# A change to a kernel

A Trainium2 kernel in raw Bass. Each change is traced through the code before it is run; then its result is given, and at the end why.

## The inputs

From the reference program:

~~~python
D_MODEL = 2048
BATCH = 1
SEQ = 256
DEPTH = 2
N_MIXERS = 3
EPS = 1e-6
SB_HEADS = 16
SB_HEAD_DIM = D_MODEL // SB_HEADS
SB_BLOCK = 128
GM_WIDTH = D_MODEL
GM_GROUPS = 16
GM_GROUP_DIM = GM_WIDTH // GM_GROUPS
GM_CHUNK = 128
RET_HEADS = 8
RET_QK_DIM = D_MODEL // RET_HEADS
RET_V_DIM = 2 * D_MODEL // RET_HEADS
RET_CHUNK = 128
ROPE_BASE = 10000.0
D_FF = -(-8 * D_MODEL // (3 * 256)) * 256
kernel_name = "hybrid_sb_gmlp_retention_trunk"
_drawn_inputs = setup_inputs
def setup_inputs(seed: int = 0) -> dict:
    key = jax.random.key(seed)
    ks = jax.random.split(key, 20)
    D, f32 = D_MODEL, jnp.float32
    n_sb = len(range(0, DEPTH, N_MIXERS))
    n_gm = len(range(1, DEPTH, N_MIXERS))
    n_ret = len(range(2, DEPTH, N_MIXERS))
    def w(k, shape, fan_in):
        return jax.random.normal(k, shape, f32) * (fan_in ** -0.5)
    def gain(k, shape):
        return 1.0 + 0.02 * jax.random.normal(k, shape, f32)
    return {
        "x": jax.random.normal(ks[0], (BATCH, SEQ, D), f32),
        "sb_norm": gain(ks[1], (n_sb, D)),
        "sb_w_qkv": w(ks[2], (n_sb, D, 3 * D), D),
        "sb_w_o": w(ks[3], (n_sb, D, D), D),
        "gm_norm": gain(ks[4], (n_gm, D)),
        "gm_w_in": w(ks[5], (n_gm, D, 2 * GM_WIDTH), D),
        "gm_v_norm": gain(ks[6], (n_gm, GM_WIDTH)),
        "gm_w_s": w(ks[7], (n_gm, GM_GROUPS, GM_CHUNK, GM_CHUNK), GM_CHUNK),
        "gm_b_s": 1.0 + 0.1 * jax.random.normal(ks[8], (n_gm, GM_GROUPS, GM_CHUNK), f32),
        "gm_w_o": w(ks[9], (n_gm, GM_WIDTH, D), GM_WIDTH),
        "ret_norm": gain(ks[10], (n_ret, D)),
        "ret_w_qkvg": w(ks[11], (n_ret, D, 6 * D), D),
        "ret_gn": gain(ks[12], (n_ret, 2 * D)),
        "ret_w_o": w(ks[13], (n_ret, 2 * D, D), 2 * D),
        "ffn_norm": gain(ks[14], (DEPTH, D)),
        "ffn_w_gate_up": w(ks[15], (DEPTH, D, 2 * D_FF), D),
        "ffn_w_down": w(ks[16], (DEPTH, D_FF, D), D_FF),
        "final_norm": gain(ks[17], (D,)),
    }
def setup_inputs(seed=0):
    import zlib
    import numpy as np
    out = dict(_drawn_inputs(seed))
    spreads = {}
    factors = {'sb_norm': 3.363,
     'gm_norm': 4.231,
     'gm_v_norm': 24.365,
     'ffn_norm': 3.083,
     'final_norm': 7.972,
     'gm_b_s': 2.741}
    for name, (base, spread) in spreads.items():
        noise = np.random.default_rng([zlib.crc32(name.encode()), seed]).standard_normal(out[name].shape)
        drawn = base * np.exp(spread * noise) if base else spread * noise
        out[name] = __import__('jax').numpy.asarray(drawn.astype(out[name].dtype))
    for name, factor in factors.items():
        out[name] = (out[name] * factor).astype(out[name].dtype)
    return out
~~~

## The kernel

This version passes the check below. Parts that the changes do not touch are left out, as marked.

~~~python
import concourse.bass as bass
from concourse import mybir
from contextlib import ExitStack
def hybrid_trunk(nc, x, sb_norm, sb_w_qkv, sb_w_o, gm_norm, gm_w_in, gm_v_norm, gm_w_s, gm_b_s, gm_w_o,
                 ffn_norm, ffn_w_gate_up, ffn_w_down, final_norm, out):
    f32 = mybir.dt.float32
    f32r = mybir.dt.float32r
    bf16 = mybir.dt.bfloat16
    ALU = mybir.AluOpType
    ACT = mybir.ActivationFunctionType
    AX = mybir.AxisListType
    P = 128
    Q = 32
    S, D = x.shape
    RT = S // P
    F = ffn_w_down.shape[1]
    CH = 512
    KD = D // P
    KF = F // P
    ND = D // CH
    NF = F // CH
    TC = CH // P
    HEADS, DH = 16, D // 16
    HG = TC
    EPS = 1e-6
    SB_SCALE = float(DH) ** -0.5
    RING = 4
    LEAD = 3
    KP = 2
    PD = KD // KP
    PF = KF // KP
    assert PD % RING == 0 and 2 * PF % RING == 0
    AT_QKV = 0
    AT_SBO = AT_QKV + 3 * ND * PD
    AT_UP = [AT_SBO + ND * PD, 0]
    AT_DOWN = [AT_UP[0] + 2 * NF * PD, 0]
    AT_GMI = AT_DOWN[0] + ND * PF
    AT_GMO = AT_GMI + 2 * ND * PD
    AT_UP[1] = AT_GMO + ND * PD
    AT_DOWN[1] = AT_UP[1] + 2 * NF * PD
    PIECES = AT_DOWN[1] + ND * PF
    SBO_PAIR = [(c, p) for ps in (range(PD - TC // KP), range(PD - TC // KP, PD)) for c in range(2) for p in ps]
    def half(v):
        return v % 2
    ctx = ExitStack()
    with ctx:
        def sb(name, shape, dt=f32):
            return ctx.enter_context(nc.sbuf_tensor(name, shape, dt))
        def sem(name):
            return ctx.enter_context(nc.semaphore(name))
        h = sb("h", [P, RT, D])
        xT = sb("xT", [P, KD, 2, S], f32r)
        xT_hi, xT_lo = xT[:, :, 0], xT[:, :, 1]
        raw = sb("raw", [P, RING, KP, CH])
        w_hi = sb("w_hi", [P, RING, KP, CH], f32r)
        w_lo = sb("w_lo", [P, RING, KP, CH], f32r)
# ... lines 57 to 64 left out
        cols = sb("cols", [P, 5 * KD])
# ... lines 66 to 77 left out
        HB = KF * S * 4
        def at(name, offset, shape, dt=f32):
            return nc.alloc_sbuf_tensor_at(name, shape, dt, offset=R0 + offset)
# ... lines 81 to 83 left out
        FREE = KD * S * 4
        CB = RT * CH * 4
# ... lines 86 to 93 left out
        ZW = 3 * P
        ZB = ZW * 4
# ... lines 96 to 103 left out
        ws_raw = at("ws_raw", FREE, [P, KD, P])
        u_s = at("u_s", FREE + KD * P * 4, [P, RT, CH])
        ws_cur = at("ws_cur", FREE + KD * P * 4 + CB, [P, TC, P])
        acc = ctx.enter_context(nc.psum_tensor("acc", [P, 2 * RT * CH], f32))
        tp = [ctx.enter_context(nc.psum_tensor(f"tp{i}", [P, TC * S], f32)) for i in range(2)]
        raw_loaded = [sem(f"raw_loaded{i}") for i in range(RING)]
        hi_ready, lo_ready, used = sem("hi_ready"), sem("lo_ready"), sem("used")
        consts_filled, consts_ready = sem("consts_filled"), sem("consts_ready")
        first_loaded, rows_loaded = sem("first_loaded"), sem("rows_loaded")
        rows_turned, cols_ready = sem("rows_turned"), sem("cols_ready")
        x_loaded = [sem(f"x_loaded{c}") for c in range(ND)]
        x0_rest_loaded, w0_half_loaded = sem("x0_rest_loaded"), sem("w0_half_loaded")
        w0_half_hi, w0_half_lo, warm_filled = sem("w0_half_hi"), sem("w0_half_lo"), sem("warm_filled")
        n_turned = [sem(f"n{m}_turned") for m in range(4)]
        n_hi = [sem(f"n{m}_hi") for m in range(4)]
        n_lo = [sem(f"n{m}_lo") for m in range(4)]
        n_sq = [sem(f"n{m}_sq") for m in range(5)]
        n_step, n_total, n_rstd = ({m: sem(f"n{m}_{what}") for m in (0, 1, 2, 3, 5)}
                                   for what in ("step", "total", "rstd"))
        q_out, k_out, v_high, v_out = sem("q_out"), sem("k_out"), sem("v_high"), sem("v_out")
        qk_turned, qkT_high, qkT_ready = sem("qk_turned"), sem("qkT_high"), sem("qkT_ready")
        z_ready, sig_ready = sem("z_ready"), sem("sig_ready")
        scan_ready, prod_ready, prob_ready = sem("scan_ready"), sem("prod_ready"), sem("prob_ready")
        pT_turned, pT_high, pT_ready = sem("pT_turned"), sem("pT_high"), sem("pT_ready")
        o_ready, o_hi, o_lo = sem("o_ready"), sem("o_hi"), sem("o_lo")
# ... lines 129 to 144 left out
        block = ctx.enter_context(nc.Block())
        def fills(base, it, per, p):
            return base // RING + it * (per // RING) + p // RING + 1
        def acc_at(chunk, rt):
            return acc[:, bass.ds(half(chunk) * (RT * CH) + rt * CH, CH)]
        def acc_both(chunk):
            return acc[:, bass.ds(half(chunk) * (RT * CH), RT * CH)].rearrange("p (r n) -> p r n", r=RT)
        def tile(t, k):
            return t[:, bass.ds(k, 1), :].rearrange("p k t -> p (k t)")
        @block.sync
        def _(sp):
            def load_x(cs, done):
                sp.dma_start(h[:, :, cs], x[:, cs].rearrange("(r p) n -> p r n", p=P)).then_inc(done, 16)
            def load(base, it, per, p, src, k0):
                if not (base == 0 and isinstance(it, int) and it == 0 and p < RING):
                    sp.wait_ge(lo_ready, base + it * per + p - RING + 1)
                sp.dma_start(raw[:, p % RING], src[:, k0:k0 + KP, :]).then_inc(raw_loaded[p % RING], 16)
            qkv = sb_w_qkv[0].rearrange("(k p) n -> p k n", p=P)
            def qkv_body(j, first):
                for sec in range(3):
                    src = qkv[:, :, bass.ds(j * CH + sec * D, CH)]
                    for p in range(PD):
                        if first and sec == 0 and p == 0:
                            load_x(slice(0, CH // 2), x_loaded[0])
                            sp.dma_start(raw[:, 0, 0:KP // 2], src[:, 0:KP // 2, :]).then_inc(w0_half_loaded, 16)
                            sp.dma_start(raw[:, 0, KP // 2:KP], src[:, KP // 2:KP, :]).then_inc(raw_loaded[0], 16)
                            load_x(slice(CH // 2, CH), x0_rest_loaded)
                            continue
                        if first and sec == 0 and 2 <= p < ND + 1:
                            load_x(slice((p - 1) * CH, p * CH), x_loaded[p - 1])
                        load(AT_QKV, j, 3 * PD, sec * PD + p, src, p * KP)
            def square(base, w, first=0):
                src = w.rearrange("(k p) n -> p k n", p=P)
                with sp.Fori(first, w.shape[1] // CH) as c:
                    for p in range(PD):
                        load(base, c, PD, p, src[:, :, bass.ds(c * CH, CH)], p * KP)
            def ffn(layer):
                up = ffn_w_gate_up[layer].rearrange("(k p) n -> p k n", p=P)
                with sp.Fori(0, NF) as i:
                    for sec in range(2):
                        src = up[:, :, bass.ds(i * CH + sec * F, CH)]
                        for p in range(PD):
                            load(AT_UP[layer], i, 2 * PD, sec * PD + p, src, p * KP)
                down = ffn_w_down[layer].rearrange("(k p) n -> p k n", p=P)
                with sp.Fori(0, ND // 2) as i:
                    for cc in range(2):
                        src = down[:, :, bass.ds(i * (2 * CH) + cc * CH, CH)]
                        for p in range(PF):
                            load(AT_DOWN[layer], i, 2 * PF, cc * PF + p, src, p * KP)
            qkv_body(0, True)
            with sp.Fori(1, ND) as j:
                qkv_body(j, False)
            w_o = sb_w_o[0].rearrange("(k p) n -> p k n", p=P)
            for s, (c, p) in enumerate(SBO_PAIR):
                load(AT_SBO, 0, 2 * PD, s, w_o[:, :, c * CH:(c + 1) * CH], p * KP)
            square(AT_SBO, sb_w_o[0], 2)
            ffn(0)
            w_in = gm_w_in[0].rearrange("(k p) n -> p k n", p=P)
            for sec in range(2):
                with sp.Fori(0, ND) as c:
                    for p in range(PD):
                        load(AT_GMI + sec * ND * PD, c, PD, p, w_in[:, :, bass.ds(c * CH + (1 - sec) * D, CH)], p * KP)
            square(AT_GMO, gm_w_o[0])
            ffn(1)
            o = out.rearrange("(r p) n -> p r n", p=P)
            for done, r, cs in ((out_r0, 0, slice(0, D)), (out_dve, 1, slice(0, D // 2)),
                                (out_act, 1, slice(D // 2, D))):
                sp.wait_ge(done, 1)
                sp.dma_start(o[:, r, cs], h[:, r, cs]).then_inc(stored, 16)
            sp.wait_ge(stored, 16 * 3)
        @block.gpsimd
        def _(pool):
            for t, v in ((ident[:, :], 0.0), (below[:, :], 1.0), (upto[:, :], 1.0), (stop[:, :], 1.0),
                         (minus_half[:, :], -0.5), (left[:, ZW:ZW + 2], 1.0)):
                nc.gpsimd.memset(t, v).then_inc(consts_filled, 1)
            pool.wait_ge(consts_filled, 6)
            def select(t, op, fill, base, pattern, mul):
                return nc.gpsimd.affine_select(out=t, in_=t, compare_op=op, fill=fill, base=base, pattern=pattern,
                                               channel_multiplier=mul)
            select(ident[:, :], ALU.not_equal, 1.0, 0, [[-1, P]], 1).then_inc(consts_ready, 1)
            select(below[:, :], ALU.is_gt, 0.0, 0, [[-1, P]], 1).then_inc(consts_ready, 1)
            select(upto[:, :], ALU.is_ge, 0.0, 0, [[1, P]], -1).then_inc(consts_ready, 1)
            select(stop[:, 0:P], ALU.is_ge, 0.0, 0, [[1, P]], -1).then_inc(consts_ready, 1)
            select(stop[:, P:3 * P], ALU.is_ge, 0.0, -P, [[1, 2 * P]], -1).then_inc(consts_ready, 1)
            for m, src in enumerate((ffn_norm[0], gm_norm[0], ffn_norm[1])):
                nc.gpsimd.dma_start(rows[m * KD:(m + 1) * KD, :],
                                    src.rearrange("(k p) -> k p", p=P)).then_inc(rows_loaded, 16)
            nc.gpsimd.dma_start(rows[3 * KD:4 * KD, :], gm_b_s[0]).then_inc(rows_loaded, 16)
            def power(m):
                pool.wait_ge(n_total[m], 1)
                nc.gpsimd.tensor_tensor(out=rstd[:, m, :], in0=total[:, m, :], in1=minus_half[:, :],
                                        op=ALU.pow).then_inc(n_rstd[m], 1)
            power(0)
            nc.gpsimd.dma_start(gain_bc[:, :], gm_v_norm[0:1, :].to_broadcast([P, D])).then_inc(vgain_loaded, 16)
            power(1)
            pool.wait_ge(used, AT_GMI)
            nc.gpsimd.dma_start(ws_raw[:, :, :], gm_w_s[0].rearrange("g t s -> t g s")).then_inc(ws_loaded, 16)
            power(2)
            power(5)
            pool.wait_ge(vn_ready, RT)
            nc.gpsimd.dma_start(gain_bc[:, :], final_norm[0:1, :].to_broadcast([P, D])).then_inc(fgain_loaded, 16)
            power(3)
            for r in range(RT):
                pool.wait_ge(total_r[r], 1)
                nc.gpsimd.tensor_tensor(out=rstd[:, 4, r:r + 1], in0=total[:, 4, r:r + 1],
                                        in1=minus_half[:, r:r + 1], op=ALU.pow).then_inc(rstd_r[r], 1)
        @block.scalar
        def _(act):
            act.dma_start(rows_first[:, :], sb_norm[0].rearrange("(k p) -> k p", p=P)).then_inc(first_loaded, 16)
            def split(base, it, per, p):
                act.wait_ge(raw_loaded[p % RING], 16 * fills(base, it, per, p))
                if not (base == 0 and isinstance(it, int) and it == 0 and p < RING):
                    act.wait_ge(used, base + it * per + p - RING + 1)
                nc.scalar.activation(w_hi[:, p % RING], raw[:, p % RING], ACT.Copy).then_inc(hi_ready, 1)
            def ahead(base, it, per, p):
                if not (base == AT_DOWN[1] and isinstance(it, int) and base + it * per + p + LEAD >= PIECES):
                    split(base, it, per, p + LEAD)
            def turned_gained(m, c, seen):
                act.wait_ge(n_turned[m], seen)
                for k in range(TC):
                    last = nc.scalar.activation(tile(xT_hi, c * TC + k),
                                                tp[0 if m or half(c) == 0 else 1][:, k * S:(k + 1) * S], ACT.Copy,
                                                scale=cols[:, bass.ds(c * TC + (m * KD + k), 1)])
                last.then_inc(n_hi[m], 1)
            def x_pair_gained(u, seen):
                act.wait_ge(n_turned[0], seen)
                for k in (2 * u, 2 * u + 1):
                    last = nc.scalar.activation(tile(xT_hi, k), tp[half(k // TC)][:, (k % TC) * S:(k % TC + 1) * S],
                                                ACT.Copy, scale=cols[:, k:k + 1])
                last.then_inc(n_hi[0], 1)
            def squares(m, c, src):
                for r in range(RT):
                    last = nc.scalar.activation(junk[:, r], src[:, r], ACT.Square,
                                                accum_out=sumsq[:, m, r, bass.ds(c, 1)])
                last.then_inc(n_sq[m], 1)
            def norm_chunk(m, c):
                turned_gained(m, c, c + 1)
                nc.scalar.activation(h[:, :, bass.ds(c * CH, CH)], res[:, :, :], ACT.Copy)
                squares(m, c, res)
            def q_or_k(j, sec, dst, done, t_end):
                act.wait_ge(used, AT_QKV + j * (3 * PD) + t_end)
                for r in range(RT):
                    last = nc.scalar.activation(dst[:, r], acc_at(j * 3 + sec, r), ACT.Copy, scale=rstd[:, 0, r:r + 1])
                last.then_inc(done, 1)
            def qkT_highs(g, second):
                act.wait_ge(qk_turned, g * 2 + (1 + second))
                dst = kT_hi if second else qT_hi
                nc.scalar.activation(dst[:, :, :], tp[second][:, :].rearrange("p (h t) -> p h t", h=HG),
                                     ACT.Copy).then_inc(qkT_high, 1)
            def v_highs(j):
                act.wait_ge(used, AT_QKV + j * (3 * PD) + 3 * PD)
                for r in range(RT):
                    last = nc.scalar.activation(v_hi[:, r], acc_at(j * 3 + 2, r), ACT.Copy, scale=rstd[:, 0, r:r + 1])
                last.then_inc(v_high, 1)
            def sigmoids(g, i):
                act.wait_ge(z_ready, g * HG + (i + 1))
                nc.scalar.activation(keep[:, :], tp[0][:, 0:ZW], ACT.Sigmoid, scale=-SB_SCALE)
                nc.scalar.activation(take[:, :], tp[0][:, 0:ZW], ACT.Sigmoid, scale=SB_SCALE).then_inc(sig_ready, 1)
            def probT_high(g, i):
                act.wait_ge(pT_turned, g * HG + (i + 1))
                nc.scalar.activation(probT_hi[:, :], tp[0][:, CH:CH + ZW], ACT.Copy).then_inc(pT_high, 1)
            def o_high(g, i):
                act.wait_ge(o_ready, g * HG + (i + 1))
                nc.scalar.activation(tile(hid_hi, g * HG + i), tp[1][:, (i % 2) * CH:(i % 2) * CH + S],
                                     ACT.Copy).then_inc(o_hi, 1)
            def attention(g, t):
                if t == 1:
                    qkT_highs(g, 0)
                if t == 3:
                    qkT_highs(g, 1)
                for i in range(HG):
                    if t == 9 + 4 * i:
                        o_high(g, i)
                    if t == 7 + 4 * i:
                        probT_high(g, i)
                for i in range(HG):
                    if t == 5 + 4 * i:
                        sigmoids(g, i)
            act.wait_ge(rows_turned, 1)
            nc.scalar.activation(cols[:, 0:KD], tp[1][:, 0:KD], ACT.Copy).then_inc(cols_ready, 1)
            act.wait_ge(cols_ready, 1)
            x_pair_gained(0, 1)
            act.wait_ge(w0_half_loaded, 16)
            nc.scalar.activation(w_hi[:, 0, 0:KP // 2], raw[:, 0, 0:KP // 2], ACT.Copy).then_inc(w0_half_hi, 1)
            act.wait_ge(raw_loaded[0], 16)
            nc.scalar.activation(w_hi[:, 0, KP // 2:KP], raw[:, 0, KP // 2:KP], ACT.Copy).then_inc(hi_ready, 1)
            x_pair_gained(1, 2)
            split(AT_QKV, 0, 3 * PD, 1)
            split(AT_QKV, 0, 3 * PD, 2)
            def qkv_round(j, with_attention):
                for t in range(3 * PD):
                    if not with_attention and t < 3:
                        x_pair_gained(2 * t + 2, 3 + t)
                        x_pair_gained(2 * t + 3, 3 + t)
                    ahead(AT_QKV, j, 3 * PD, t)
                    if not with_attention:
                        if 3 <= t < 3 + ND:
                            c = t - 3
                            if c:
                                act.wait_ge(n_sq[0], c)
                            squares(0, c, h[:, :, c * CH:(c + 1) * CH])
                        if t == 6:
                            act.wait_ge(rows_turned, 2)
                            nc.scalar.activation(cols[:, KD:5 * KD], tp[0][:, 0:4 * KD],
                                                 ACT.Copy).then_inc(cols_ready, 1)
                    if t == PD - 1:
                        if not with_attention:
                            act.wait_ge(n_rstd[0], 1)
                        q_or_k(j, 0, q_s, q_out, PD)
                    if t == 2 * PD - 1:
                        q_or_k(j, 1, k_s, k_out, 2 * PD)
                    if t == 3 * PD - 1:
                        v_highs(j)
                    if with_attention:
                        attention(j - 1, t)
# ... lines 360 to 363 left out
            for s in range(2 * PD):
# ... lines 365 to 376 left out
                if s == 2 * PD - 1:
                    norm_chunk(1, 0)
            def residual_rest(m, base, first):
                with act.Fori(first, ND) as c:
                    for p in range(PD):
                        ahead(base, c, PD, p)
                        if p == 1:
                            norm_chunk(m, c - 1)
            residual_rest(1, AT_SBO, 2)
            def gate_silu(layer, i):
                act.wait_ge(used, AT_UP[layer] + PD + i * (2 * PD))
                for r in range(RT):
                    last = nc.scalar.activation(gate[:, r], acc_at(0, r), ACT.Silu,
                                                scale=rstd[:, 1 + 2 * layer, r:r + 1])
                last.then_inc(gate_ready[layer], 1)
            def hidden_high(layer, i):
                act.wait_ge(f_turned[layer], i + 1)
                nc.scalar.activation(hid_hi[:, bass.ds(i * TC, TC), :],
                                     tp[1][:, :].rearrange("p (k t) -> p k t", k=TC), ACT.Copy).then_inc(f_hi[layer], 1)
            def ffn_up(layer):
                m = 1 + 2 * layer
# ... lines 398 to 422 left out
            def gelu(c, dst):
                act.wait_ge(used, AT_GMI + PD + c * PD)
                for r in range(RT):
                    last = nc.scalar.activation(dst[r], acc_at(c, r), ACT.Gelu_apprx_tanh, scale=rstd[:, 2, r:r + 1])
                last.then_inc(gelu_ready, 1)
            def ws_evac(n):
                act.wait_ge(ws_turned, n + 1)
                nc.scalar.activation(wsT[:, n * 8:(n + 1) * 8, :], tp[1][:, :].rearrange("p (g t) -> p g t", g=8),
                                     ACT.Copy).then_inc(wsT_ready, 1)
            for p in range(PD):
                ahead(AT_GMI, 0, PD, p)
# ... lines 434 to 446 left out
            def y_high(c):
                act.wait_ge(y_turned, c + 1)
                nc.scalar.activation(hid_hi[:, bass.ds(c * TC, TC), :],
                                     tp[0][:, :].rearrange("p (k t) -> p k t", k=TC), ACT.Copy).then_inc(y_hi, 1)
            def u_chunk(c, carried):
                for p in range(PD):
                    ahead(AT_GMI + ND * PD, c, PD, p)
                    if p == 1 and carried:
                        y_high(c - 1)
                    if p == PD - 1:
                        gelu(c + ND, [u_s[:, r] for r in range(RT)])
# ... lines 458 to 466 left out
            def final_squares(c):
                act.wait_ge(res_ready[3], c + 1)
                squares(4, c, h[:, :, c * CH:(c + 1) * CH])
            def last_squares():
                for r in range(RT):
                    act.wait_ge(res_ready[3], ND + r)
                    nc.scalar.activation(junk[:, r], h[:, r, (ND - 1) * CH:ND * CH], ACT.Square,
                                         accum_out=sumsq[:, 4, r, ND - 1:ND]).then_inc(n_sq[4], 1)
# ... lines 475 to 487 left out
            act.wait_ge(gained, ND + 1)
            nc.scalar.activation(h[:, 1, D // 2:], h[:, 1, D // 2:], ACT.Copy, scale=rstd[:, 4, 1:2]).then_inc(out_act, 1)
        @block.vector
        def _(dve):
            def split(base, it, per, p):
                dve.wait_ge(hi_ready, base + it * per + p + 1)
                nc.vector.tensor_tensor(w_lo[:, p % RING], raw[:, p % RING], w_hi[:, p % RING].bitcast(f32),
                                        ALU.subtract).then_inc(lo_ready, 1)
            def ahead(base, it, per, p):
                if not (base == AT_DOWN[1] and isinstance(it, int) and base + it * per + p + LEAD >= PIECES):
                    split(base, it, per, p + LEAD)
            def gained_low(m, c, seen):
                dve.wait_ge(n_hi[m], seen)
                for k in range(TC):
                    last = nc.vector.scalar_tensor_tensor(
                        out=tile(xT_lo, c * TC + k), in0=tp[0 if m or half(c) == 0 else 1][:, k * S:(k + 1) * S],
                        scalar=cols[:, bass.ds(c * TC + (m * KD + k), 1)], in1=tile(xT_hi, c * TC + k).bitcast(f32),
                        op0=ALU.mult, op1=ALU.subtract)
                last.then_inc(n_lo[m], 1)
            def x_pair_low(u):
                dve.wait_ge(n_hi[0], u + 1)
                for k in (2 * u, 2 * u + 1):
                    last = nc.vector.scalar_tensor_tensor(
                        out=tile(xT_lo, k), in0=tp[half(k // TC)][:, (k % TC) * S:(k % TC + 1) * S],
                        scalar=cols[:, k:k + 1], in1=tile(xT_hi, k).bitcast(f32), op0=ALU.mult, op1=ALU.subtract)
                last.then_inc(n_lo[0], 1)
            def mean_square(m, seen):
                dve.wait_ge(n_sq[m], seen)
                nc.vector.tensor_reduce(out=total[:, m, :], in_=sumsq[:, m], op=ALU.add, axis=AX.X).then_inc(n_step[m], 1)
                dve.wait_ge(n_step[m], 1)
                nc.vector.tensor_scalar(total[:, m, :], total[:, m, :], 1.0 / D, EPS, ALU.mult,
                                        ALU.add).then_inc(n_total[m], 1)
            def add_residual(which, chunk, seen, dst):
                dve.wait_ge(used, seen)
                nc.vector.tensor_tensor(dst, acc_both(chunk), h[:, :, bass.ds(chunk * CH, CH)],
                                        ALU.add).then_inc(res_ready[which], 1)
            def v_lows(j):
                dve.wait_ge(v_high, j + 1)
                for r in range(RT):
                    last = nc.vector.scalar_tensor_tensor(out=v_lo[:, r], in0=acc_at(j * 3 + 2, r),
                                                          scalar=rstd[:, 0, r:r + 1], in1=v_hi[:, r].bitcast(f32),
                                                          op0=ALU.mult, op1=ALU.subtract)
                last.then_inc(v_out, 1)
            def qkT_lows(g, second):
                dve.wait_ge(qkT_high, g * 2 + (1 + second))
                dst, high = (kT_lo, kT_hi) if second else (qT_lo, qT_hi)
                nc.vector.tensor_tensor(dst[:, :, :], tp[second][:, :].rearrange("p (h t) -> p h t", h=HG),
                                        high[:, :, :].bitcast(f32), ALU.subtract).then_inc(qkT_ready, 1)
            def probT_lows(g, i):
                dve.wait_ge(pT_high, g * HG + (i + 1))
                nc.vector.tensor_tensor(probT_lo[:, :], tp[0][:, CH:CH + ZW], probT_hi[:, :].bitcast(f32),
                                        ALU.subtract).then_inc(pT_ready, 1)
            def break_stick(g, i):
                n = g * HG + (i + 1)
                dve.wait_ge(sig_ready, n)
                nc.vector.tensor_tensor_scan(left[:, ZW - 1::-1], keep[:, ZW - 1::-1], stop[:, ZW - 1::-1], 1.0,
                                             ALU.mult, ALU.max).then_inc(scan_ready, 1)
                dve.wait_ge(scan_ready, n)
                nc.vector.tensor_tensor(prob[:, :], take[:, :], left[:, 1:ZW + 1], ALU.mult).then_inc(prod_ready, 1)
                dve.wait_ge(prod_ready, n)
                for b in (0, 2):
                    last = nc.vector.tensor_tensor(prob[:, b * P:(b + 1) * P], prob[:, b * P:(b + 1) * P], below[:, :],
                                                   ALU.mult)
                last.then_inc(prob_ready, 1)
            def o_low(g, i):
                dve.wait_ge(o_hi, g * HG + (i + 1))
                nc.vector.tensor_tensor(tile(hid_lo, g * HG + i), tp[1][:, (i % 2) * CH:(i % 2) * CH + S],
                                        tile(hid_hi, g * HG + i).bitcast(f32), ALU.subtract).then_inc(o_lo, 1)
            def attention(g, t):
                if t == 1:
                    qkT_lows(g, 0)
                if t == 3:
                    qkT_lows(g, 1)
                for i in range(HG):
                    if t == 9 + 4 * i:
                        o_low(g, i)
                    if t == 7 + 4 * i:
                        probT_lows(g, i)
                for i in range(HG):
                    if t == 5 + 4 * i:
                        break_stick(g, i)
            nc.vector.memset(junk[:, :, :], 0.0).then_inc(warm_filled, 1)
            dve.wait_ge(cols_ready, 1)
            x_pair_low(0)
            dve.wait_ge(w0_half_hi, 1)
            nc.vector.tensor_tensor(w_lo[:, 0, 0:KP // 2], raw[:, 0, 0:KP // 2], w_hi[:, 0, 0:KP // 2].bitcast(f32),
                                    ALU.subtract).then_inc(w0_half_lo, 1)
            dve.wait_ge(hi_ready, 1)
            nc.vector.tensor_tensor(w_lo[:, 0, KP // 2:KP], raw[:, 0, KP // 2:KP],
                                    w_hi[:, 0, KP // 2:KP].bitcast(f32), ALU.subtract).then_inc(lo_ready, 1)
            x_pair_low(1)
            split(AT_QKV, 0, 3 * PD, 1)
            split(AT_QKV, 0, 3 * PD, 2)
            dve.wait_ge(consts_ready, 5)
            def qkv_round(j, with_attention):
                for t in range(3 * PD):
                    if t < 3 and not with_attention:
                        x_pair_low(2 * t + 2)
                        x_pair_low(2 * t + 3)
                    ahead(AT_QKV, j, 3 * PD, t)
                    if t == 6 and not with_attention:
                        mean_square(0, ND)
                    if with_attention:
                        attention(j - 1, t)
                    if t == 3 * PD - 1:
                        if not with_attention:
                            dve.wait_ge(n_rstd[0], 1)
                        v_lows(j)
            qkv_round(0, False)
            with dve.Fori(1, ND) as j:
                qkv_round(j, True)
            g = ND - 1
            for s in range(2 * PD):
# ... lines 601 to 614 left out
                if s == 2 * PD - 1:
                    gained_low(1, 0, 1)
                    dve.wait_ge(n_sq[1], 1)
                    add_residual(0, 1, AT_SBO + 2 * PD, res[:, :, :])
            def residual_rest(which, m, base, first):
                with dve.Fori(first, ND) as c:
                    for p in range(PD):
                        ahead(base, c, PD, p)
                        if p == 1:
                            gained_low(m, c - 1, c)
                        if p == PD - 1:
                            dve.wait_ge(n_sq[m], c)
                            add_residual(which, c, base + PD + c * PD, res[:, :, :])
            residual_rest(0, 1, AT_SBO, 2)
            def up_out(layer, i):
                dve.wait_ge(used, AT_UP[layer] + 2 * PD + i * (2 * PD))
                dve.wait_ge(gate_ready[layer], i + 1)
                for r in range(RT):
                    last = nc.vector.scalar_tensor_tensor(
                        out=res[:, r], in0=acc_at(1, r), scalar=rstd[:, 1 + 2 * layer, r:r + 1], in1=gate[:, r],
                        op0=ALU.mult, op1=ALU.mult)
                last.then_inc(f_res[layer], 1)
# ... lines 637 to 646 left out
            def hidden_low(layer, i):
                dve.wait_ge(f_hi[layer], i + 1)
                ks = bass.ds(i * TC, TC)
                nc.vector.tensor_tensor(hid_lo[:, ks, :], tp[1][:, :].rearrange("p (k t) -> p k t", k=TC),
                                        hid_hi[:, ks, :].bitcast(f32), ALU.subtract).then_inc(f_lo[layer], 1)
            def ffn_up(layer):
                m = 1 + 2 * layer
# ... lines 654 to 686 left out
            def v_stats(c):
                dve.wait_ge(gelu_ready, c + 1)
                for r in range(RT):
                    last = nc.vector.bn_stats(tile(stats[:, r], c), vn[:, r, bass.ds(c * CH, CH)])
                last.then_inc(stats_ready, 1)
# ... lines 692 to 704 left out
            def norm_v(r):
                dve.wait_ge(n_rstd[5], 1)
                nc.vector.tensor_scalar(vn[:, r], vn[:, r], moments[:, r, 0:1], rstd[:, 5, r:r + 1], ALU.subtract,
                                        ALU.mult).then_inc(vn_step, 1)
                dve.wait_ge(vn_step, r + 1)
                nc.vector.tensor_tensor(vn[:, r], vn[:, r], gain_bc[:, :], ALU.mult).then_inc(vn_ready, 1)
            def ws_mask(c):
                for g in range(TC):
                    last = nc.vector.tensor_tensor(ws_cur[:, g], tile(wsT, c * TC + g), upto[:, :], ALU.mult)
                last.then_inc(ws_cur_ready, 1)
# ... lines 715 to 725 left out
            def y_low(c):
                dve.wait_ge(y_hi, c + 1)
                ks = bass.ds(c * TC, TC)
                nc.vector.tensor_tensor(hid_lo[:, ks, :], tp[0][:, :].rearrange("p (k t) -> p k t", k=TC),
                                        hid_hi[:, ks, :].bitcast(f32), ALU.subtract).then_inc(y_lo, 1)
            dve.wait_ge(stats_ready, ND)
            for r in range(RT):
# ... lines 733 to 765 left out
            def gain_final(c):
                dve.wait_ge(n_sq[4], c + 1)
                for r in range(RT):
                    last = nc.vector.tensor_tensor(h[:, r, c * CH:(c + 1) * CH], h[:, r, c * CH:(c + 1) * CH],
                                                   gain_bc[:, c * CH:(c + 1) * CH], ALU.mult)
                last.then_inc(gained, 1)
# ... lines 772 to 784 left out
            def last_add(r):
                nc.vector.tensor_tensor(h[:, r, last_cs], acc_at(ND - 1, r), h[:, r, last_cs],
                                        ALU.add).then_inc(res_ready[3], 1)
            def last_mean_square(r):
                dve.wait_ge(n_sq[4], ND + r)
                nc.vector.tensor_reduce(out=total[:, 4, r:r + 1], in_=sumsq[:, 4, r], op=ALU.add,
                                        axis=AX.X).then_inc(step_r[r], 1)
                dve.wait_ge(step_r[r], 1)
                nc.vector.tensor_scalar(total[:, 4, r:r + 1], total[:, 4, r:r + 1], 1.0 / D, EPS, ALU.mult,
                                        ALU.add).then_inc(total_r[r], 1)
                nc.vector.tensor_tensor(h[:, r, last_cs], h[:, r, last_cs], gain_bc[:, last_cs],
                                        ALU.mult).then_inc(gained, 1)
            dve.wait_ge(first_rows, ND // 2)
            last_add(0)
            last_mean_square(0)
            dve.wait_ge(used, PIECES)
            last_add(1)
            dve.wait_ge(rstd_r[0], 1)
            dve.wait_ge(gained, ND)
            nc.vector.tensor_scalar(h[:, 0], h[:, 0], rstd[:, 4, 0:1], None, ALU.mult).then_inc(out_r0, 1)
            last_mean_square(1)
            dve.wait_ge(rstd_r[1], 1)
            nc.vector.tensor_scalar(h[:, 1, 0:D // 2], h[:, 1, 0:D // 2], rstd[:, 4, 1:2], None,
                                    ALU.mult).then_inc(out_dve, 1)
        @block.tensor
        def _(pe):
            def piece(base, it, per, p, chunk, k0, K, hi, lo, halves=False):
                if halves:
                    pe.wait_ge(w0_half_lo, 1)
                else:
                    pe.wait_ge(lo_ready, base + it * per + p + 1)
                for k in range(KP):
                    if halves and k == KP // 2:
                        pe.wait_ge(lo_ready, base + it * per + p + 1)
                    kt = k0 + k
                    for r in range(RT):
                        rs = slice(r * P, (r + 1) * P)
                        dst = acc_at(chunk, r)
                        nc.tensor.matmul(dst, hi[:, kt, rs], w_hi[:, p % RING, k], start=(kt == 0), stop=False)
                        nc.tensor.matmul(dst, hi[:, kt, rs], w_lo[:, p % RING, k], start=False, stop=False)
                        last = nc.tensor.matmul(dst, lo[:, kt, rs], w_hi[:, p % RING, k], start=False,
                                                stop=(kt == K - 1))
                last.then_inc(used, 1)
            def turn(dst, src):
                for k in range(TC):
                    for r in range(RT):
                        last = nc.tensor.transpose(dst[:, k * S + r * P:k * S + (r + 1) * P],
                                                   src[:, r, k * P:(k + 1) * P], ident[:, :])
                return last
            def turn_rows(dst, src, n):
                nc.tensor.transpose(dst, src[:, :], ident[0:n, 0:n]).then_inc(rows_turned, 1)
            def turn_x(c):
                pe.wait_ge(x_loaded[c], 16)
                if c == 1:
                    pe.wait_ge(cols_ready, 1)
                if c >= 2:
                    pe.wait_ge(n_lo[0], 2 * (c - 1))
                turn(tp[c % 2], h[:, :, c * CH:(c + 1) * CH]).then_inc(n_turned[0], 1)
            def turn_x0(u, loaded):
                pe.wait_ge(loaded, 16)
                for k in (2 * u, 2 * u + 1):
                    for r in range(RT):
                        last = nc.tensor.transpose(tp[0][:, k * S + r * P:k * S + (r + 1) * P],
                                                   h[:, r, k * P:(k + 1) * P], ident[:, :])
                last.then_inc(n_turned[0], 1)
            def warm_up(n):
                pe.wait_ge(warm_filled, 1)
                for _ in range(n):
                    nc.tensor.matmul(acc[:, 0:CH], junk[:, 0, 0:P], junk[:, 0, :], start=True, stop=True)
            def turn_qk(g, second):
                if not second:
                    pe.wait_ge(q_out, g + 1)
                    pe.wait_ge(k_out, g + 1)
                    pe.wait_ge(v_out, g + 1)
                turn(tp[second], k_s if second else q_s).then_inc(qk_turned, 1)
# ... lines 860 to 872 left out
            def turn_prob(g, i):
                pe.wait_ge(prob_ready, g * HG + (i + 1))
                if i:
                    pe.wait_ge(pT_ready, g * HG + i)
                for b in range(3):
                    last = nc.tensor.transpose(tp[0][:, CH + b * P:CH + (b + 1) * P], prob[:, b * P:(b + 1) * P],
                                               ident[:, :])
                last.then_inc(pT_turned, 1)
# ... lines 881 to 898 left out
                        values(g, i)
                    if t == 7 + 4 * i:
                        turn_prob(g, i)
                for i in range(HG):
                    if t == 5 + 4 * i:
                        scores(g, i)
            def qkv_round(j, with_attention):
                for sec in range(3):
                    for p in range(PD):
                        t = sec * PD + p
                        if p == 0 and (with_attention or sec == 2):
                            pe.wait_ge((k_out, v_out, q_out)[sec], j + (1 if sec == 2 else 0))
                        if not with_attention and sec == 0:
                            pe.wait_ge(n_lo[0], p + 1)
                        piece(AT_QKV, j, 3 * PD, t, j * 3 + sec, p * KP, KD, xT_hi, xT_lo,
                              halves=not with_attention and t == 0)
                        if not with_attention and t < 3:
                            turn_x(1 + t)
                        if not with_attention and t == 5:
                            pe.wait_ge(rows_loaded, 4 * 16)
                            turn_rows(tp[0][:, 0:4 * KD], rows, 4 * KD)
                        if with_attention:
                            attention(j - 1, t)
            warm_up(7)
            pe.wait_ge(consts_ready, 1)
            pe.wait_ge(first_loaded, 16)
            turn_rows(tp[1][:, 0:KD], rows_first, KD)
            turn_x0(0, x_loaded[0])
            turn_x0(1, x0_rest_loaded)
            qkv_round(0, False)
            with pe.Fori(1, ND) as j:
                qkv_round(j, True)
            g = ND - 1
            pe.wait_ge(k_out, ND)
            for s, (c, p) in enumerate(SBO_PAIR):
                if p * KP >= (ND - 1) * TC and c == 0:
                    pe.wait_ge(o_lo, p * KP + KP)
                elif s == 0:
                    pe.wait_ge(o_lo, (ND - 1) * HG)
                if p == 0 and c == 1:
                    pe.wait_ge(v_out, ND)
                piece(AT_SBO, 0, 2 * PD, s, c, p * KP, KD, hid_hi, hid_lo)
                if s == 0:
                    turn_qk(g, 0)
# ... lines 943 to 952 left out
            turn(tp[0], res).then_inc(n_turned[1], 1)
            def residual_rest(which, m, base, hi, lo, first):
                with pe.Fori(first, ND) as c:
                    for p in range(PD):
                        piece(base, c, PD, p, c, p * KP, KD, hi, lo)
                        if p == 1:
                            pe.wait_ge(res_ready[which], c)
                            turn(tp[0], res).then_inc(n_turned[m], 1)
            residual_rest(0, 1, AT_SBO, hid_hi, hid_lo, 2)
            def ffn_up(layer, which):
                m = 1 + 2 * layer
                for t in range(2 * PD):
                    p = t % PD
                    if t == 0:
                        pe.wait_ge(n_lo[m], ND - 1)
                    if t == (ND - 1) * TC // KP:
                        pe.wait_ge(n_lo[m], ND)
                    piece(AT_UP[layer], 0, 2 * PD, t, t // PD, p * KP, KD, xT_hi, xT_lo)
                    if t == 1:
# ... lines 972 to 994 left out
            for p in range(PD):
                if p == 0:
                    pe.wait_ge(n_lo[2], ND - 1)
                if p * KP == (ND - 1) * TC:
                    pe.wait_ge(n_lo[2], ND)
                piece(AT_GMI, 0, PD, p, 0, p * KP, KD, xT_hi, xT_lo)
                if p == 1:
# ... lines 1002 to 1049 left out
            for it in range(ND // 2):
# ... lines 1051 to 1061 left out
                for r in range(RT):
                    rs = slice(r * P, (r + 1) * P)
                    dst = acc_at(1, r)
                    for t in (2 * PF - 2, 2 * PF - 1):
                        if r == 0:
                            pe.wait_ge(lo_ready, AT_DOWN[1] + it * (2 * PF) + t + 1)
                        for k in range(KP):
                            kt = (t - PF) * KP + k
# ... lines 1070 to 1077 left out
_INS = ["x", "sb_norm", "sb_w_qkv", "sb_w_o", "gm_norm", "gm_w_in", "gm_v_norm", "gm_w_s", "gm_b_s", "gm_w_o",
        "ffn_norm", "ffn_w_gate_up", "ffn_w_down", "final_norm"]
def kernel(**inputs):
# ... lines 1081 to 1086 left out
    for name in _INS:
# ... lines 1088 to 1093 left out
        args.append(nc.dram_tensor(f"in_{name}", a.shape, _mybir.dt.from_np(a.dtype), kind="ExternalInput").ap())
    rows, width = arrays["in_x"].shape
    out = nc.dram_tensor("out_0", (rows, width), _mybir.dt.float32, kind="ExternalOutput").ap()
# ... lines 1097 to 1100 left out
~~~

## The check

Each version is built for the chip and then run in the instruction-level simulator with its race detector on. The run must end, and the outputs must be finite and agree with the reference within bounds. A version can fail by a data race, a semaphore race, a deadlock, NaN or inf, wrong values, a read of memory that it has not written, or a refusal by the build. The simulator fills memory that was never written with NaN and refuses most reads of bytes that still belong to an earlier tile.

## Change 1, to the kernel above

~~~diff
--- before.py
+++ after.py
@@ -113,7 +113,7 @@
         rows_turned, cols_ready = sem("rows_turned"), sem("cols_ready")
         x_loaded = [sem(f"x_loaded{c}") for c in range(ND)]
         x0_rest_loaded, w0_half_loaded = sem("x0_rest_loaded"), sem("w0_half_loaded")
-        w0_half_hi, w0_half_lo, warm_filled = sem("w0_half_hi"), sem("w0_half_lo"), sem("warm_filled")
+        half_hi, half_lo, warm_filled = sem("half_hi"), sem("half_lo"), sem("warm_filled")
         n_turned = [sem(f"n{m}_turned") for m in range(4)]
         n_hi = [sem(f"n{m}_hi") for m in range(4)]
         n_lo = [sem(f"n{m}_lo") for m in range(4)]
@@ -165,8 +165,8 @@
                     src = qkv[:, :, bass.ds(j * CH + sec * D, CH)]
                     for p in range(PD):
                         if first and sec == 0 and p == 0:
+                            sp.dma_start(raw[:, 0, 0:KP // 2], src[:, 0:KP // 2, :]).then_inc(w0_half_loaded, 16)
                             load_x(slice(0, CH // 2), x_loaded[0])
-                            sp.dma_start(raw[:, 0, 0:KP // 2], src[:, 0:KP // 2, :]).then_inc(w0_half_loaded, 16)
                             sp.dma_start(raw[:, 0, KP // 2:KP], src[:, KP // 2:KP, :]).then_inc(raw_loaded[0], 16)
                             load_x(slice(CH // 2, CH), x0_rest_loaded)
                             continue
@@ -266,12 +266,14 @@
                                                 tp[0 if m or half(c) == 0 else 1][:, k * S:(k + 1) * S], ACT.Copy,
                                                 scale=cols[:, bass.ds(c * TC + (m * KD + k), 1)])
                 last.then_inc(n_hi[m], 1)
-            def x_pair_gained(u, seen):
+            def x_tiles_gained(ks, seen):
                 act.wait_ge(n_turned[0], seen)
-                for k in (2 * u, 2 * u + 1):
-                    last = nc.scalar.activation(tile(xT_hi, k), tp[half(k // TC)][:, (k % TC) * S:(k % TC + 1) * S],
-                                                ACT.Copy, scale=cols[:, k:k + 1])
-                last.then_inc(n_hi[0], 1)
+                for k in ks:
+                    nc.scalar.activation(tile(xT_hi, k), tp[half(k // TC)][:, (k % TC) * S:(k % TC + 1) * S], ACT.Copy,
+                                         scale=cols[:, k:k + 1]).then_inc(n_hi[0], 1)
+            def split_half(p, n, done):
+                ks = slice(n * KP // 2, (n + 1) * KP // 2)
+                nc.scalar.activation(w_hi[:, p, ks], raw[:, p, ks], ACT.Copy).then_inc(done, 1)
             def squares(m, c, src):
                 for r in range(RT):
                     last = nc.scalar.activation(junk[:, r], src[:, r], ACT.Square,
@@ -320,22 +322,25 @@
                 for i in range(HG):
                     if t == 5 + 4 * i:
                         sigmoids(g, i)
+            act.wait_ge(w0_half_loaded, 16)
+            split_half(0, 0, half_hi)
             act.wait_ge(rows_turned, 1)
             nc.scalar.activation(cols[:, 0:KD], tp[1][:, 0:KD], ACT.Copy).then_inc(cols_ready, 1)
             act.wait_ge(cols_ready, 1)
-            x_pair_gained(0, 1)
-            act.wait_ge(w0_half_loaded, 16)
-            nc.scalar.activation(w_hi[:, 0, 0:KP // 2], raw[:, 0, 0:KP // 2], ACT.Copy).then_inc(w0_half_hi, 1)
+            x_tiles_gained((0, 1), 1)
             act.wait_ge(raw_loaded[0], 16)
-            nc.scalar.activation(w_hi[:, 0, KP // 2:KP], raw[:, 0, KP // 2:KP], ACT.Copy).then_inc(hi_ready, 1)
-            x_pair_gained(1, 2)
-            split(AT_QKV, 0, 3 * PD, 1)
+            split_half(0, 1, hi_ready)
+            x_tiles_gained((2, 3), 2)
+            act.wait_ge(raw_loaded[1], 16)
+            split_half(1, 0, half_hi)
+            split_half(1, 1, hi_ready)
+            x_tiles_gained((4, 5), 3)
             split(AT_QKV, 0, 3 * PD, 2)
+            x_tiles_gained((6, 7), 3)
             def qkv_round(j, with_attention):
                 for t in range(3 * PD):
-                    if not with_attention and t < 3:
-                        x_pair_gained(2 * t + 2, 3 + t)
-                        x_pair_gained(2 * t + 3, 3 + t)
+                    if not with_attention and t in (1, 2):
+                        x_tiles_gained(range((t + 1) * TC, (t + 2) * TC), 3 + t)
                     ahead(AT_QKV, j, 3 * PD, t)
                     if not with_attention:
                         if 3 <= t < 3 + ND:
@@ -504,13 +509,18 @@
                         scalar=cols[:, bass.ds(c * TC + (m * KD + k), 1)], in1=tile(xT_hi, c * TC + k).bitcast(f32),
                         op0=ALU.mult, op1=ALU.subtract)
                 last.then_inc(n_lo[m], 1)
-            def x_pair_low(u):
-                dve.wait_ge(n_hi[0], u + 1)
-                for k in (2 * u, 2 * u + 1):
-                    last = nc.vector.scalar_tensor_tensor(
+            def x_tiles_low(ks):
+                for k in ks:
+                    dve.wait_ge(n_hi[0], k + 1)
+                    nc.vector.scalar_tensor_tensor(
                         out=tile(xT_lo, k), in0=tp[half(k // TC)][:, (k % TC) * S:(k % TC + 1) * S],
-                        scalar=cols[:, k:k + 1], in1=tile(xT_hi, k).bitcast(f32), op0=ALU.mult, op1=ALU.subtract)
-                last.then_inc(n_lo[0], 1)
+                        scalar=cols[:, k:k + 1], in1=tile(xT_hi, k).bitcast(f32), op0=ALU.mult,
+                        op1=ALU.subtract).then_inc(n_lo[0], 1)
+            def split_half(p, n, ready, seen, done):
+                ks = slice(n * KP // 2, (n + 1) * KP // 2)
+                dve.wait_ge(ready, seen)
+                nc.vector.tensor_tensor(w_lo[:, p, ks], raw[:, p, ks], w_hi[:, p, ks].bitcast(f32),
+                                        ALU.subtract).then_inc(done, 1)
             def mean_square(m, seen):
                 dve.wait_ge(n_sq[m], seen)
                 nc.vector.tensor_reduce(out=total[:, m, :], in_=sumsq[:, m], op=ALU.add, axis=AX.X).then_inc(n_step[m], 1)
@@ -567,23 +577,21 @@
                     if t == 5 + 4 * i:
                         break_stick(g, i)
             nc.vector.memset(junk[:, :, :], 0.0).then_inc(warm_filled, 1)
+            split_half(0, 0, half_hi, 1, half_lo)
             dve.wait_ge(cols_ready, 1)
-            x_pair_low(0)
-            dve.wait_ge(w0_half_hi, 1)
-            nc.vector.tensor_tensor(w_lo[:, 0, 0:KP // 2], raw[:, 0, 0:KP // 2], w_hi[:, 0, 0:KP // 2].bitcast(f32),
-                                    ALU.subtract).then_inc(w0_half_lo, 1)
-            dve.wait_ge(hi_ready, 1)
-            nc.vector.tensor_tensor(w_lo[:, 0, KP // 2:KP], raw[:, 0, KP // 2:KP],
-                                    w_hi[:, 0, KP // 2:KP].bitcast(f32), ALU.subtract).then_inc(lo_ready, 1)
-            x_pair_low(1)
-            split(AT_QKV, 0, 3 * PD, 1)
+            x_tiles_low((0, 1))
+            split_half(0, 1, hi_ready, 1, lo_ready)
+            x_tiles_low((2, 3))
+            split_half(1, 0, half_hi, 2, half_lo)
+            split_half(1, 1, hi_ready, 2, lo_ready)
+            x_tiles_low((4, 5))
             split(AT_QKV, 0, 3 * PD, 2)
+            x_tiles_low((6, 7))
             dve.wait_ge(consts_ready, 5)
             def qkv_round(j, with_attention):
                 for t in range(3 * PD):
-                    if t < 3 and not with_attention:
-                        x_pair_low(2 * t + 2)
-                        x_pair_low(2 * t + 3)
+                    if t in (1, 2) and not with_attention:
+                        x_tiles_low(range((t + 1) * TC, (t + 2) * TC))
                     ahead(AT_QKV, j, 3 * PD, t)
                     if t == 6 and not with_attention:
                         mean_square(0, ND)
@@ -808,15 +816,19 @@
                                     ALU.mult).then_inc(out_dve, 1)
         @block.tensor
         def _(pe):
-            def piece(base, it, per, p, chunk, k0, K, hi, lo, halves=False):
-                if halves:
-                    pe.wait_ge(w0_half_lo, 1)
+            def piece(base, it, per, p, chunk, k0, K, hi, lo, first=False):
+                if first and p < 2:
+                    pe.wait_ge(half_lo, p + 1)
                 else:
                     pe.wait_ge(lo_ready, base + it * per + p + 1)
                 for k in range(KP):
-                    if halves and k == KP // 2:
-                        pe.wait_ge(lo_ready, base + it * per + p + 1)
                     kt = k0 + k
+                    if first:
+                        if p == 0 and k == KP // 2:
+                            turn_x0(1, x0_rest_loaded)
+                        if p < 2 and k == KP // 2:
+                            pe.wait_ge(lo_ready, p + 1)
+                        pe.wait_ge(n_lo[0], kt + 1)
                     for r in range(RT):
                         rs = slice(r * P, (r + 1) * P)
                         dst = acc_at(chunk, r)
@@ -838,7 +850,7 @@
                 if c == 1:
                     pe.wait_ge(cols_ready, 1)
                 if c >= 2:
-                    pe.wait_ge(n_lo[0], 2 * (c - 1))
+                    pe.wait_ge(n_lo[0], TC * (c - 1))
                 turn(tp[c % 2], h[:, :, c * CH:(c + 1) * CH]).then_inc(n_turned[0], 1)
             def turn_x0(u, loaded):
                 pe.wait_ge(loaded, 16)
@@ -908,10 +920,8 @@
                         t = sec * PD + p
                         if p == 0 and (with_attention or sec == 2):
                             pe.wait_ge((k_out, v_out, q_out)[sec], j + (1 if sec == 2 else 0))
-                        if not with_attention and sec == 0:
-                            pe.wait_ge(n_lo[0], p + 1)
                         piece(AT_QKV, j, 3 * PD, t, j * 3 + sec, p * KP, KD, xT_hi, xT_lo,
-                              halves=not with_attention and t == 0)
+                              first=not with_attention and sec == 0)
                         if not with_attention and t < 3:
                             turn_x(1 + t)
                         if not with_attention and t == 5:
@@ -924,7 +934,7 @@
             pe.wait_ge(first_loaded, 16)
             turn_rows(tp[1][:, 0:KD], rows_first, KD)
             turn_x0(0, x_loaded[0])
-            turn_x0(1, x0_rest_loaded)
+            warm_up(4)
             qkv_round(0, False)
             with pe.Fori(1, ND) as j:
                 qkv_round(j, True)
~~~

### Trace

1. Hunks in order.
- H1: renames semaphores to `half_hi`, `half_lo`.
- H2: SP issues the `raw[:,0,0:1]` load before the first `load_x`.
- H3: ACT `x_tiles_gained` increments `n_hi[0]` per tile; new `split_half` writes `w_hi[:, p, ks]`.
- H4: ACT prologue reordered; slot 1 split in halves; tiles 4–7 move before the round, 8–15 stay at t=1,2.
- H5: DVE `x_tiles_low` waits `n_hi[0]>=k+1` and increments `n_lo[0]` per tile; DVE `split_half` writes `w_lo`.
- H6: DVE prologue mirrors H4.
- H7: PE `piece(first=...)` waits `half_lo`, `lo_ready`, `n_lo[0]>=kt+1`, and calls `turn_x0(1)` inside piece 0.
- H8: `turn_x` waits `n_lo[0]>=TC*(c-1)`.
- H9: the per-piece `n_lo[0]` wait is removed.
- H10: `turn_x0(1)` is replaced by `warm_up(4)` into `acc[:, 0:CH]`.

2. Constants: S=256, RT=2, KD=16, TC=4, KP=2, PD=8, ND=4. `tp[i]` is 1024 fp32 per partition, two 2 KiB banks. Tile k occupies columns (k%4)*256 onward of `tp[half(k//4)]`. Tiles 0,1 therefore share bank A of `tp[0]` and tiles 2,3 bank B. Tiles 4,5 share bank A of `tp[1]`, 6,7 its bank B. All accesses span 128 partitions.

3. H2. Each DMA keeps its own semaphore (`w0_half_loaded`, `x_loaded[0]`, `raw_loaded[0]`, `x0_rest_loaded`), and each consumer waits for the full 16. Issue order carries nothing here.

4. Counts. `n_turned[0]`: `turn_x0(0)` gives 1, `turn_x0(1)` gives 2, `turn_x(1..3)` give 3, 4, 5. ACT waits 1 for tiles (0,1), 2 for (2,3), 3 for (4,5) and (6,7), 4 at t=1 for tiles 8–11, 5 at t=2 for 12–15. These match. ACT produces tiles in order 0..15, so `n_hi[0]=k+1` means tile k is written; DVE consumes in the same order, so `n_lo[0]=k+1` likewise. `half_hi` reaches 1 (slot 0, k=0) then 2 (slot 1, k=0); `hi_ready` reaches 1, 2, then 3 from `split(...,2)`. DVE waits `half_hi` 1, `hi_ready` 1, `half_hi` 2, `hi_ready` 2, `hi_ready` 3. Each of these semaphores is incremented only by compute instructions of a single engine, so no wait on them is ambiguous.

5. Weight ring. Piece 0: `half_lo>=1` covers k=0 and `lo_ready>=1` covers k=1. Piece 1: `half_lo>=2`, then `lo_ready>=2`. Pieces 2..7 take the `else` branch, `lo_ready>=p+1`. `act.wait_ge(raw_loaded[1], 16)` equals 16*fills(0,0,24,1)=16. SP refills slot 0 (p=4) after `lo_ready>=1`, which DVE raises after both halves were read. The ring is consistent.

6. Can it deadlock? The order below is consistent with every wait. ACT: half 0, cols, tiles 0,1. DVE: half 0, tiles 0,1. PE piece 0, k=0 needs `n_lo>=1`; at k=1 it runs `turn_x0(1)`, then needs `lo_ready>=1`. ACT's `split_half(0,1)` precedes its wait for `n_turned>=2`, and DVE's precedes tiles (2,3), so this is met. PE then runs `turn_x(1)`. Piece 1 needs `half_lo>=2`, `n_lo>=3,4`, `lo_ready>=2`, all upstream of ACT's wait for 3. `turn_x(2)` waits `n_lo>=4`. Piece 2 needs `lo_ready>=3` and `n_lo>=5,6`. `turn_x(3)` waits `n_lo>=8`: ACT (6,7) needs only `n_turned>=3`. Piece 4 needs `n_lo>=9,10`: ACT t=0 `ahead` splits piece 3 with no `used` wait, then t=1 does tiles 8–11. At t=1 `ahead` splits piece 4 with `used>=1`; t=2 does tiles 12–15 and splits piece 5 with `used>=2`. Piece 7 needs `n_lo>=16`. No cycle forms.

7. Overwrites of `tp`. `turn_x(2)` rewrites `tp[0]` after `n_lo>=4`, so tiles 0–3 were read by DVE, and by ACT through `n_hi`. `turn_x(3)` rewrites `tp[1]` after `n_lo>=8`. `turn_x(1)` waits `cols_ready>=1`. `turn_rows(tp[0]...)` at t=5 follows piece 5's `n_lo>=12`, covering tiles 8–11. `turn_x0(1)` writes bank B of `tp[0]` while tiles 0,1 are read from bank A, which is a different bank. The removed H9 wait is replaced by the finer `kt+1` wait.

8. H10. `warm_up(4)` reads `junk` after `warm_filled`. ACT's first write of `junk` (`squares` at t=3) follows ACT waits on later PE increments (`n_turned`, `used`). Piece 0's `start=(kt == 0)` matmul overwrites `acc[:, 0:CH]` afterwards. The Trainium skill ("PSUM — Partial Sum Buffer") states that matmuls start and complete in program order. The transposes inserted mid-accumulation clear bits only in their own `tp[0]` bank, so the `acc` groups are untouched.

9. Do ACT and DVE now read one PSUM bank at once? Before the change, `last.then_inc(n_hi[0], 1)` fired after both tiles of a pair, and a pair is exactly one bank. DVE entered the bank only after ACT had left it, and ACT's next pair lay in the other bank. Now the increment is per tile: `scale=cols[:, k:k + 1]).then_inc(n_hi[0], 1)`.
First trip: ACT reads `tp[0][:, 0:256]`, `n_hi=1`. DVE passes `dve.wait_ge(n_hi[0], 1)` and reads `tp[0][:, 0:256]` for `xT_lo` tile 0. ACT, with no wait between the loop's instructions, reads `tp[0][:, 256:512]` for tile 1. Both ranges are in bank A on all four quadrants. DVE's earlier waits (`half_hi>=1`, `cols_ready>=1`) precede ACT's tile 1, and ACT has no wait on `n_lo[0]` at all. Nothing orders DVE tile 0 against ACT tile 1.
Middle trip: tiles 8,9 in `tp[0]` bank A repeat the pattern, DVE on 8 while ACT is on 9. Last trip: DVE on tile 14 against ACT on tile 15 in `tp[1]` bank B. All eight pairs have it.

10. Is read against read a fault? The same PSUM page states that two different engines on one bank and quadrant collide, that this includes a ScalarE read against a VectorE read on disjoint columns, and that it raises `PSUM_COLLISION` and corrupts reads. The overlap is also the natural timing, since DVE's tile 0 starts exactly when ACT begins tile 1. This is a PSUM bank conflict.

11. Operands and names. The new instructions use the same operand kinds: ACT copy SBUF to SBUF or PSUM to SBUF, DVE with at most a single PSUM input. `turn_x0` is defined after `piece` but before `piece` is called. The ACT and DVE loops calling `qkv_round` for later rounds, and the attention parts, are partly left out; the printed lines use `n_hi[0]` and `n_lo[0]` only in round 0.

12. Weighing. Counts, ring, overwrites and deadlock all close on quoted waits. One fault remains: the unordered ACT and DVE reads of the same `tp` bank, first at tiles 0/1, present in the wait structure on every schedule. Values could still come out right if read-read bank sharing went unflagged, so some chance of a pass remains. The forecast is a data race by PSUM bank conflict.

Verdict before the run: it fails with a data race (chance of passing: 27 in 100).

### Result

The version failed with a data race.

~~~text
PsumBankConflict: PSUM bank conflict (core 0): DVE READ(tp0) and the earlier Activation READ(tp0) both use PSUM bank 4, partitions 0-31, and nothing orders them: the earlier instruction is Activation instruction #5 and engine DVE is only synchronized with Activation instructions through #4.
Prior Instruction I-1705 : ACT Activation out=[dt.float32r@xT_set+512:[[8192, 128], [1, 256]]] in=[dt.float32@tp0_set+256:[[1024, 128], [1, 256]], 0, dt.float32@cols_set+1:[[80, 128], [1, 1]], 0] func=ActivationFunctionType.Copy  update:S[n0_hi]++1
Current Instruction I-3727 : DVE TensorScalarPtr wait:S[n0_hi]>=1 out=[dt.float32r@xT_set+256:[[8192, 128], [1, 256]]] in=[dt.float32@tp0_set:[[1024, 128], [1, 256]], dt.float32@cols_set:[[80, 128], [1, 1]], dt.float32@xT_set:[[8192, 128], [1, 256]]] op0=AluOpType.mult reverse0=False op1=AluOpType.subtract reverse1=False apply_transpose=False is_tensor_scalar_addr=False is_scalar_tensor_tensor=True is_tensor_tensor_scan=False negate_second_output=False  update:S[n0_lo]++1
~~~

## Trying a fix

Step 9 found this: Activation I-1705 is tile 1 (`tp0_set+256`), DVE I-3727 is tile 0 after `S[n0_hi]>=1`, both in PSUM bank 4. DVE needs the count for the bank's whole pair; its wait alone can change, keeping both increments per tile.

~~~diff
--- before.py
+++ after.py
@@ -512,5 +512,5 @@
             def x_tiles_low(ks):
                 for k in ks:
-                    dve.wait_ge(n_hi[0], k + 1)
+                    dve.wait_ge(n_hi[0], k - k % 2 + 2)
                     nc.vector.scalar_tensor_tensor(
                         out=tile(xT_lo, k), in0=tp[half(k // TC)][:, (k % TC) * S:(k % TC + 1) * S],
~~~

For tiles 0 and 1 DVE now waits for 2, for tiles 14 and 15 for 16, so ACT has left each bank before DVE reads it. ACT takes both tiles of a pair with no wait between them, so no deadlock cycle is added, and `n_lo[0]` still reaches 16. The remaining risk is a second fault among the reordered weight halves or the transposes inside piece 0; their counts close. Chance of passing: 91 in 100.

The patched version passed the check.

The run confirms that the wait for the pair's count orders both reads, and that the weight halves and the transposes inside piece 0 raise nothing further; the patched version was not run on a chip. The patch cures the fault and gives up one overlap, DVE on a pair's first tile beside ACT on its second. PE still waits for `n_lo[0]` tile by tile. The other hunks were run together, so none is proven alone.

## Why change 1 failed

The rule comes from the Trainium skill, "PSUM — Partial Sum Buffer": two engines may not access one bank and quadrant at once, reads on disjoint columns included. The original kernel was protected by `last.then_inc(n_hi[0], 1)`, which fired only after both tiles of a pair. A chip could be harmed too where the two reads overlap in time (not run): that page reports `PSUM_COLLISION`, status 1004, and mostly wrong data for colliding readers.

The trace in hindsight. Step 9 decided it: it named the two reads and the wait between them, and step 10 supplied the rule. The result settles the doubt in step 12: the checker does flag read-against-read sharing of a bank. The patched version differs only in DVE's wait and passes, which fits steps 3 to 8 for the simulated run. Step 11 counted the DVE loop that calls `qkv_round` for later rounds among the parts partly left out, but `with dve.Fori(1, ND) as j:` and its call are printed; of the two loops only ACT's is left out, and nothing in the verdict rests on it.

To carry over. When a semaphore between two engines that access a PSUM tensor changes, for example from per group to per tile, work out which tiles share a 2 KiB bank on the same 32-partition quadrant. Check that every access of one engine there is ordered against every access of the other: the second engine's wait covers the first engine's last access, or the first engine's later accesses wait for the second.
